# A change to a kernel

A Trainium2 kernel in Tile. Each change is traced through the code before it is run; then its result is given, and at the end why.

## The inputs

From the reference program:

~~~python
D_MODEL = 2048
BATCH = 1
SEQ = 256
DEPTH = 1
P_DIM = 256
EPS = 1e-6
NEG = -1e30
BRANCH_WIDTH = 2048
N_BRANCH = 3
A_INNER = BRANCH_WIDTH
A_HEAD_DIM = 64
A_HEADS = A_INNER // A_HEAD_DIM
A_GROUPS = 8
A_STATE = 128
A_CONV = 4
A_CONV_CH = A_INNER + 2 * A_GROUPS * A_STATE
A_CHUNK = 128
B_HEADS = 16
B_KV_HEADS = 4
B_HEAD_DIM = BRANCH_WIDTH // B_HEADS
B_KV_DIM = B_KV_HEADS * B_HEAD_DIM
CMP_LEN = 32
CMP_STRIDE = 16
CMP_HIDDEN = 256
SEL_LEN = 64
SEL_TOPK = 16
SEL_LOCAL = 2
WINDOW = 512
Q_BLOCK = 128
C_HEADS = 8
C_HEAD_DIM = BRANCH_WIDTH // C_HEADS
C_CHUNK = 128
ROPE_BASE = 10000.0
IN_SIZES = (
    A_INNER, A_INNER, A_GROUPS * A_STATE, A_GROUPS * A_STATE, A_HEADS,
    BRANCH_WIDTH, B_KV_DIM, B_KV_DIM, B_KV_DIM, B_KV_DIM, B_KV_DIM, B_KV_DIM, 3 * B_HEADS, BRANCH_WIDTH,
    BRANCH_WIDTH, BRANCH_WIDTH, BRANCH_WIDTH, BRANCH_WIDTH,
    N_BRANCH * D_MODEL,
)
IN_DIM = sum(IN_SIZES)
kernel_name = 'hybrid_ssd_nsa_retention_block'
~~~

The reference program's inputs, by name, type and shape:

~~~text
x: float32 [1, 256, 2048]
p: float32 [1, 1, 256, 256]
norm_pre: float32 [1, 2048]
norm_post: float32 [1, 2048]
w_in: float32 [1, 2048, 27728]
conv_w: float32 [1, 4, 4096]
conv_b: float32 [1, 4096]
dt_bias: float32 [1, 32]
a_log: float32 [1, 32]
d_skip: float32 [1, 32]
ssm_norm: float32 [1, 2048]
cmp_pe: float32 [1, 2, 32, 128]
cmp_w1: float32 [1, 2, 4096, 256]
cmp_w2: float32 [1, 2, 256, 128]
ret_norm: float32 [1, 2048]
w_branch: float32 [1, 3, 2048, 2048]
w_out: float32 [1, 2048, 2048]
ple_proj: float32 [1, 256, 2048]
ple_gate: float32 [1, 2048, 2048]
ple_norm: float32 [1, 2048]
~~~

## The kernel

This version passes the check below. Parts that the changes do not touch are left out, as marked.

~~~python
from contextlib import ExitStack
import numpy as np
import concourse.bass as bass
import concourse.tile as tile
from concourse import mybir
F32 = mybir.dt.float32
F32R = mybir.dt.float32r
AF = mybir.ActivationFunctionType
ALU = mybir.AluOpType
AX = mybir.AxisListType
P = 128
D = 2048
KT = D // P
T = 256
EPS = 1e-6
NEG = -1e30
CH = 512
OFF = dict(xa=0, za=2048, ba=4096, ca=5120, dta=6144, q=6176, kc=8224, vc=8736, ks=9248, vs=9760,
           kw=10272, vw=10784, gb=11296, zb=11344, qc=13392, kcc=15440, vcc=17488, zc=19536, gm=21584)
def plan():
    s = []
    def add(kind, n):
        s.extend(((kind, n), j) for j in range(4))
    def mix(a, b):
        for j in range(4):
            s.append((a, j))
            s.append((b, j))
    for kind, cnt in (("ba", 2), ("ca", 2), ("xa", 4), ("za", 4)):
        for n in range(cnt):
            add(kind, n)
            if kind == "ba" and n == 0:
                s.append((("sm", 0), 0))
    for n in range(4):
        add("gmA", n)
        add("wA", n)
    add("kc", 0)
    add("vc", 0)
    mix(("ks", 0), ("cmp", 0))
    mix(("vs", 0), ("cmp", 1))
    add("kw", 0)
    add("vw", 0)
    for n in range(4):
        add("q", n)
        add("zb", n)
    for n in range(4):
        add("gmB", n)
        add("wB", n)
    for n in range(4):
        add("qc", n)
        add("kcc", n)
        add("vcc", n)
    for n in range(4):
        add("zc", n)
    for n in range(4):
        add("gmC", n)
    for n in range(4):
        add("wC", n)
    for n in range(4):
        add("wo", n)
    s.append((("pp", 0), 0))
    s.append((("pp", 0), 1))
    for n in range(4):
        add("pg", n)
    return s
POOL = {(("pp", 0), 1), (("pg", 0), 0), (("pg", 0), 1)}
class K:
    pass
DEBUG = False
def build(ctx, tc, I, out, HB=4, WARM=10):
    nc = tc.nc
    ST = plan()
    SM = ST.index((("sm", 0), 0))
    PC = [p for p in ST if p != (("sm", 0), 0)]
    const = ctx.enter_context(tc.tile_pool(name="const", bufs=1))
    big = ctx.enter_context(tc.tile_pool(name="big", bufs=1))
    stream = ctx.enter_context(tc.tile_pool(name="stream", bufs=1))
    work = ctx.enter_context(tc.tile_pool(name="work", bufs=1))
    psum = ctx.enter_context(tc.tile_pool(name="psum", bufs=1, space=bass.MemoryType.PSUM))
    ctx.enter_context(tc.manual_schedule())
    _n = [0]
    def nm(x):
        _n[0] += 1
        return f"{x}_{_n[0]}"
    def W(tag, shape, bufs=2, dt=F32):
        return work.tile(shape, dt, name=nm(tag), tag=tag, bufs=bufs)
    def BIG(tag, shape, dt=F32):
        return big.tile(shape, dt, name=nm(tag), tag=tag, bufs=1)
    def PS(tag, shape, bufs):
        return psum.tile(shape, F32, name=nm(tag), tag=tag, bufs=bufs)
    def mmbank():
        return PS("mm", [P, CH], 3)
    def tpbank(shape):
        return PS("tp", shape, 2)
    def bgbank(shape):
        return PS("bg", shape, 3)
    mm = nc.tensor.matmul
    def mm1(o, lhsT, rhs):
        mm(o, lhsT, rhs, start=True, stop=True)
    def cp(o, i, **kw):
        nc.scalar.activation(o, i, AF.Copy, **kw)
    def tt(o, a_, b_, op, eng=None):
        (eng or nc.vector).tensor_tensor(out=o, in0=a_, in1=b_, op=op)
    def bcm(ap, n):
        return ap.unsqueeze(1).to_broadcast([ap.shape[0], n, ap.shape[1]])
    def bcl(ap, n):
        return ap.unsqueeze(2).to_broadcast([ap.shape[0], ap.shape[1], n])
    cst = const.tile([P, I["cst"].shape[1]], F32, name="cst")
    vec = const.tile([P, I["vec"].shape[1]], F32, name="vec")
    npre = const.tile([P, KT], F32, name="npre")
    nc.scalar.dma_start(npre, I["npre"])
    def views(t_, table):
        r = K()
        o = 0
        for n, shp in table:
            w = int(np.prod(shp))
            ap = t_[:, o:o + w]
            if len(shp) == 2:
                ap = ap.rearrange("p (a b) -> p a b", a=shp[0])
            setattr(r, n, ap)
            o += w
        return r
    CP = views(cst, CST)
    V = views(vec, VEC)
    ident = CP.ident
    mhalf = const.tile([P, 1], F32, name="mhalf")
    nc.vector.memset(mhalf, -0.5)
    ones = const.tile([P, 1], F32, name="ones")
    nc.vector.memset(ones, 1.0)
    def rsqrt(dst, src, n):
        w = src.shape[-1]
        t = W("rs", [P, w], 2)
        nc.vector.tensor_scalar(t, src, 1.0 / n, EPS, ALU.mult, ALU.add)
        tt(dst, t, mhalf.to_broadcast([P, w]), ALU.pow, nc.gpsimd)
    def tr(dst, src, k=P):
        nc.tensor.transpose(dst, src, ident[0:k, 0:k])
    raw, hi_, lo_ = {}, {}, {}
    NH = 2 * len(PC)
    def load(s):
        raw[s] = stream.tile([P, 4 * CH], F32, name=nm("raw"), tag="raw", bufs=3)
        if s >= 4:
            nc.sync.dma_start(raw[s], I["wst"][s])
            return
        step = 1 if s == 0 else 2
        for k in range(0, 4, step):
            kk = slice(4 * s + k, 4 * s + k + step)
            nc.sync.dma_start(xtr[:, kk, :], I["xT"][:, kk, :])
            nc.sync.dma_start(raw[s][:, k * CH:(k + step) * CH], I["wst"][s][:, k * CH:(k + step) * CH])
    def split_hi(h):
        hi_[h] = stream.tile([P, 2 * CH], F32R, name=nm("hi"), tag="hi", bufs=HB)
        cp(hi_[h], raw[h // 2][:, (h % 2) * 2 * CH:(h % 2 + 1) * 2 * CH])
    def split_lo(h):
        lo_[h] = stream.tile([P, 2 * CH], F32R, name=nm("lo"), tag="lo", bufs=HB)
        tt(lo_[h], raw[h // 2][:, (h % 2) * 2 * CH:(h % 2 + 1) * 2 * CH], hi_[h].bitcast(F32), ALU.subtract,
           nc.gpsimd if PC[h // 2] in POOL and h % 2 else None)
    xh = BIG("xh", [P, KT, T], F32R)
    xl = BIG("xl", [P, KT, T], F32R)
    xtr = BIG("yh", [P, KT, T])
    xsq = BIG("yl", [P, KT, T])
    ssq = BIG("y", [P, 2, T])
    wz = W("u1", [P, CH], 2, mybir.dt.bfloat16)
    nc.vector.memset(wz, 0.0)
    wps = bgbank([P, CH])
    for i in range(WARM):
        mm(wps, wz[:, 0:P], wz, start=True, stop=True)
    def first_split(h):
        hi_[h] = stream.tile([P, 2 * CH], F32R, name=nm("hi"), tag="hi", bufs=HB)
        lo_[h] = stream.tile([P, 2 * CH], F32R, name=nm("lo"), tag="lo", bufs=HB)
        for k in range(2):
            kk = 2 * h + k
            cp(xh[:, kk, :], xtr[:, kk, :], scale=npre[:, kk:kk + 1])
            nc.vector.scalar_tensor_tensor(xl[:, kk, :], xtr[:, kk, :], npre[:, kk:kk + 1], xh[:, kk, :].bitcast(F32),
                                           ALU.mult, ALU.subtract)
            r = raw[h // 2][:, ((h % 2) * 2 + k) * CH:((h % 2) * 2 + k + 1) * CH]
            sl = slice(k * CH, (k + 1) * CH)
            cp(hi_[h][:, sl], r)
            tt(lo_[h][:, sl], r, hi_[h][:, sl].bitcast(F32), ALU.subtract)
    rstd = const.tile([P, 2], F32, name="rstd")
    rsc = const.tile([P, 2], F32, name="rsc")
    qsc = const.tile([P, 2, 8], F32, name="qsc")
    ksc = const.tile([P, 2, 8], F32, name="ksc")
    strir = const.tile([P, P], F32R, name="strir")
    rk = [rstd[:, t:t + 1] for t in range(2)]
    def square(h):
        nc.scalar.activation(xsq[:, 2 * h:2 * h + 2, :], xtr[:, 2 * h:2 * h + 2, :], AF.Square)
        if h:
            tt(ssq, xsq[:, 0:2, :] if h == 1 else ssq, xsq[:, 2 * h:2 * h + 2, :], ALU.add, nc.gpsimd)
    def g_stats():
        ps = bgbank([P, 2])
        for t in range(2):
            for i in range(2):
                mm(ps[:, t:t + 1], ssq[:, i, t * P:(t + 1) * P], ones, start=i == 0, stop=i == 1)
        yield
        rsqrt(rstd, ps, D)
        nc.vector.tensor_scalar_mul(rsc, rstd, 128.0 ** -0.5)
        for t in range(2):
            nc.vector.tensor_scalar_mul(qsc[:, t, :], CP.xi[:, t, :], rk[t])
            nc.vector.tensor_scalar_mul(ksc[:, t, :], CP.gneg[:, t, :], rk[t])
        cp(strir, CP.stri)
    sg = const.tile([P, 2, 48], F32, name="sg")
    dt = const.tile([P, 2, 32], F32, name="dt")
    a = const.tile([P, 2, 32], F32, name="a")
    ahl = const.tile([P, 2, 2, 32], F32R, name="ahl")
    dend = const.tile([P, 32], F32, name="dend")
    eacs = const.tile([P, 32], F32, name="eacs")
    S = K()
    S.ev = {}
    done = set()
    def sm_load():
        S.wsr = stream.tile([P, KT, 80], F32, name="wsr", tag="raw", bufs=3)
        nc.sync.dma_start(S.wsr, I["ws"])
    def sm_split():
        S.ws = BIG("mg", [P, 2, KT, 80], F32R)
        cp(S.ws[:, 0], S.wsr)
        tt(S.ws[:, 1], S.wsr, S.ws[:, 0].bitcast(F32), ALU.subtract)
    def sm_mm():
        S.smp = mmbank()
        for k in range(KT):
            for i, (x_, w_) in enumerate(((xh, 0), (xh, 1), (xl, 0))):
                mm(S.smp[0:80, 0:T], S.ws[:, w_, k, :], x_[:, k, :], start=(k == 0 and i == 0),
                   stop=(k == KT - 1 and i == 2))
    def g_small():
        yield
        sT = W("u1", [80, T], 2)
        cp(sT, S.smp[0:80, 0:T])
        yield
        pst = tpbank([P, 2, 80])
        for t in range(2):
            tr(pst[:, t, :], sT[:, t * P:(t + 1) * P], 80)
        yield
        v = W("dtv", [P, 2, 32], 1)
        for t in range(2):
            nc.vector.scalar_tensor_tensor(v[:, t, :], pst[:, t, 0:32], rk[t], V.dtb, ALU.mult, ALU.add)
            nc.scalar.activation(sg[:, t, :], pst[:, t, 32:80], AF.Sigmoid, scale=rk[t])
        e = W("dte", [P, 2, 32], 1)
        nc.vector.scalar_tensor_tensor(e, v, -1.0, v, ALU.mult, ALU.min)
        nc.scalar.activation(e, e, AF.Exp)
        ea = W("dta", [P, 32], 1)
        nc.scalar.activation(ea, V.alog, AF.Exp)
        z = W("dtz", [P, 2, 32], 1)
        nc.vector.tensor_scalar_add(z, e, 2.0)
        nc.vector.reciprocal(z, z)
        nc.vector.tensor_mul(z, z, e)
        w2 = W("dtw", [P, 2, 32], 1)
        nc.vector.tensor_mul(w2, z, z)
        pl = W("dtp", [P, 2, 32], 1)
        nc.vector.tensor_scalar_mul(pl, w2, 1.0 / 17.0)
        for c in (15, 13, 11, 9, 7, 5, 3):
            nc.vector.scalar_tensor_tensor(pl, pl, 1.0 / c, w2, ALU.add, ALU.mult)
        nc.vector.scalar_tensor_tensor(pl, pl, 1.0, z, ALU.add, ALU.mult)
        nc.vector.tensor_scalar_max(v, v, 0.0)
        nc.vector.scalar_tensor_tensor(dt, pl, 2.0, v, ALU.mult, ALU.add)
        for t in range(2):
            nc.vector.scalar_tensor_tensor(a[:, t, :], ea, -1.0, dt[:, t, :], ALU.mult, ALU.mult)
        cp(ahl[:, 0], a)
        tt(ahl[:, 1], a, ahl[:, 0].bitcast(F32), ALU.subtract)
        for _ in range(5):
            yield
        ps = bgbank([P, 2, 32])
        mm1(ps[:, 0, :], CP.stri, a[:, 0, :])
        mm1(ps[:, 1, :], CP.tri, a[:, 1, :])
        yield
        nc.scalar.activation(dend, ps[:, 0, :], AF.Exp)
        nc.scalar.activation(eacs, ps[:, 1, :], AF.Exp)
    def evac_raw(ps, scale):
        r = W("ev", [P, CH], 4)
        cp(r, ps, scale=scale)
        return r
    def to_T(rows, pair):
        tp = tpbank([P, 2, T])
        for jj in range(2):
            for t in range(2):
                c0 = (2 * pair + jj) * P
                tr(tp[:, jj, t * P:(t + 1) * P], rows[t][:, c0:c0 + P])
        return tp
    def evs(kind, n):
        return [S.ev[kind, n, t] for t in range(2)]
    def conv_ct(cv, tp, ct, jj):
        nc.scalar.activation(cv[:, jj, :], tp[:, jj, :], AF.Identity, scale=V.cw[:, ct, 3:4], bias=V.cb[:, ct:ct + 1])
        for j in (2, 1, 0):
            sh = 3 - j
            nc.vector.scalar_tensor_tensor(cv[:, jj, sh:], tp[:, jj, :T - sh], V.cw[:, ct, j:j + 1], cv[:, jj, sh:],
                                           ALU.mult, ALU.add)
    def g_ba(n):
        if n == 0:
            S.BC = BIG("yl", [P, 16, T])
            S.misc = BIG("mg", [P, 2, D])
            S.y = BIG("y", [P, 2, D])
            S.Bn = S.misc[:, 1, 0:1024].rearrange("p (g n) -> p g n", g=8)
        rows = evs("ba", n)
        yield from conv4(rows, 16 + 4 * n, S.BC[:, 4 * n:4 * n + 4, :])
        tp = tpbank([P, 4, P])
        for g in range(4):
            tr(tp[:, g, :], S.BC[:, 4 * n + g, 0:P])
        yield
        cp(S.Bn[:, 4 * n:4 * n + 4, :], tp)
    def conv4(rows, ct0, dest):
        for pr in range(2):
            tp = to_T(rows, pr)
            yield
            cv = W("u1", [P, 2, T], 2)
            for jj in range(2):
                conv_ct(cv, tp, ct0 + 2 * pr + jj, jj)
            if pr == 1:
                yield
                yield
            nc.scalar.activation(dest[:, 2 * pr:2 * pr + 2, :], cv, AF.Silu)
            yield
        yield
        yield
    def g_ca(n):
        rows = evs("ca", n)
        yield from conv4(rows, 24 + 4 * n, S.BC[:, 8 + 4 * n:12 + 4 * n, :])
        S.CB = S.misc[:, 0, :].rearrange("p (c g l) -> p c g l", c=2, g=8)
        for c in range(2):
            csl = slice(c * P, (c + 1) * P)
            ps = bgbank([P, 4, P])
            for g in range(4):
                mm1(ps[:, g, :], S.BC[:, 4 * n + g, csl], S.BC[:, 8 + 4 * n + g, csl])
            yield
            tt(S.CB[:, c, 4 * n:4 * n + 4, :], ps, bcm(CP.tri, 4), ALU.mult)
            if c == 0:
                yield
    def g_xa(n):
        rows = evs("xa", n)
        hsl = slice(8 * n, 8 * n + 8)
        ysl = slice(n * CH, (n + 1) * CH)
        yv = [S.y[:, c, ysl] for c in range(2)]
        yvh = [v.rearrange("p (h d) -> p h d", h=8) for v in yv]
        xs = [W("u2", [P, 2, T], 2) for _ in range(2)]
        asg = {}
        Ms = {}
        def prep(c, gi):
            if gi == 0:
                asg[c, gi] = [W("u4", [P, 4, P], 2, F32R) for _ in range(2)]
            else:
                g_ = W("gate", [P, 2, 4, P], 1, F32R)
                asg[c, gi] = [g_[:, 0], g_[:, 1]]
            g4 = 4 * (2 * n + gi)
            for i in range(2):
                tt(asg[c, gi][i], bcl(ahl[:, i, c, g4:g4 + 4].bitcast(F32), P), bcm(CP.tri, 4), ALU.mult, nc.gpsimd)
        def seg(c, gi):
            p_ = bgbank([P, 4, P])
            for i in range(2):
                mm(p_, strir, asg[c, gi][i], start=i == 0, stop=i == 1)
            return p_
        def decay(c, gi, p_):
            M = Ms[c, gi] = W("u5", [P, 4, P], 2)
            nc.scalar.activation(M, p_, AF.Exp)
            tt(M, M, bcm(S.CB[:, c, 2 * n + gi, :], 4), ALU.mult)
        def ydiag(c):
            yd = bgbank([P, CH])
            for gi in range(2):
                for h in range(4):
                    hh = gi * 4 + h
                    mm1(yd[:, hh * 64:(hh + 1) * 64], Ms[c, gi][:, h, :], xdt[c][:, hh, :])
            return yd
        def back(c):
            tp = tpbank([P, CH])
            for j in range(4):
                tr(tp[:, j * P:(j + 1) * P], xs[j // 2][:, j % 2, c * P:(c + 1) * P])
            return tp.rearrange("p (h d) -> p h d", h=8)
        def back_post(c, tph):
            xd = W("u3", [P, 8, 64], 4)
            tt(xd, tph, bcl(dt[:, c, hsl], 64), ALU.mult)
            tt(yvh[c], tph, bcl(V.dsk[:, hsl], 64), ALU.mult)
            return xd
        for pr in range(2):
            tp = to_T(rows, pr)
            yield
            if pr == 1:
                nc.scalar.activation(xs[0], cv, AF.Silu)
            cv = W("u1", [P, 2, T], 2)
# ... lines 373 to 416 left out
        tt(yv[1], yv[1], tmp.rearrange("p h d -> p (h d)"), ALU.add, nc.gpsimd)
        done.add(("xa", n))
    def ev_z(ps, kind, n, t):
        assert (("xa", n) if kind == "za" else ("vcc", n)) in done
        sz = W("ev", [P, CH], 4)
        nc.scalar.activation(sz, ps, AF.Silu, scale=rk[t])
        ysl = S.y[:, t, n * CH:(n + 1) * CH]
        tt(ysl, ysl, sz, ALU.mult)
    def put_T(tp, hi, lo, ct, gain):
        if gain is None:
            cp(hi[:, ct:ct + 2, :], tp)
            tt(lo[:, ct:ct + 2, :], tp, hi[:, ct:ct + 2, :].bitcast(F32), ALU.subtract)
            return
        for jj in range(2):
            c = ct + jj
            cp(hi[:, c, :], tp[:, jj, :], scale=gain[:, c:c + 1])
            nc.vector.scalar_tensor_tensor(lo[:, c, :], tp[:, jj, :], gain[:, c:c + 1], hi[:, c, :].bitcast(F32),
                                           ALU.mult, ALU.subtract)
    def y_tiles():
        S.yh = BIG("yh", [P, KT, T], F32R)
        S.yl = BIG("yl", [P, KT, T], F32R)
    def g_z(kind, n, gain):
        if n == 0:
# ... lines 440 to 442 left out
        for pr in range(2):
            tp = to_T([S.y[:, t, n * CH:(n + 1) * CH] for t in range(2)], pr)
            yield
            put_T(tp, S.yh, S.yl, 4 * n + 2 * pr, gain)
            if kind == "za":
                jk = W("u6", [P, CH], 2)
# ... lines 449 to 451 left out
        if kind == "za" and n == 3:
            s2 = W("s2", [P, 2], 1)
            nc.vector.tensor_reduce(s2, S.ssA, AX.X, ALU.add)
            S.rA = const.tile([P, 2], F32, name="rA")
            rsqrt(S.rA, s2, D)
    def g_k(kind):
        rows = evs(kind, 0)
        if kind == "ks":
            S.k2 = BIG("yh", [P, 2, 4, 2, T], F32R)
        b = 0 if kind == "ks" else 1
        for pr in range(2):
            tp = to_T(rows, pr)
# ... lines 464 to 469 left out
    def g_cmpin(i):
        rows = evs("kc" if i == 0 else "vc", 0)
        kcT = W("gate", [P, 4, T], 1)
        for pr in range(2):
# ... lines 474 to 477 left out
        if i == 0:
            S.blk = [BIG("yl", [P, 32, 120], F32R), None]
            S.w2 = W("u2", [P, 2, 2, P], 2)
            nc.sync.dma_start(S.w2, I["w2"])
            S.sid = W("u2", [P, P], 2)
            nc.sync.dma_start(S.sid, I["sid"])
        else:
            S.blk[1] = BIG("y", [P, 32, 120], F32R)
        bl = S.blk[i]
        prev = None
        for l0 in (0, 8, 16, 24, None):
            yield
            cur = None
            if l0 is not None:
                bf = W("u1", [P, 8, 4, 15], 2)
                m, lo = divmod(l0, 16)
                src = kcT.rearrange("p g (j l) -> p g l j", l=16)[:, :, lo:lo + 8, m:m + 15]
                for g in range(4):
                    tt(bf[:, :, g, :], src[:, g], bcl(V.pe[:, i, l0:l0 + 8], 15), ALU.add, nc.gpsimd)
# ... lines 497 to 502 left out
            yield
        done.add(("cmpin", i))
    def cmp_mm(i, j, h):
        assert ("cmpin", i) in done
        if j == 0 and h == 0:
            S.cacc = bgbank([P, CH])
        H = 2 * PC.index((("cmp", i), j)) + h
        for l4 in range(4):
            l = 8 * j + 4 * h + l4
            for q, w_ in enumerate((hi_[H], lo_[H])):
                mm(S.cacc[0:120, 0:256], S.blk[i][:, l, :], w_[:, l4 * 256:(l4 + 1) * 256],
                   start=(l == 0 and q == 0), stop=(l == 31 and q == 1))
    def g_cmpout(i):
        ps = S.cacc
# ... lines 517 to 544 left out
        S.vc2 = W("vc2", [48, 4, P], 1, F32R)
        cp(S.vc2, op[0:48])
        tt(S.vc2[32:48], op[32:48], S.vc2[32:48].bitcast(F32), ALU.subtract)
    def g_q(g):
# ... lines 549 to 552 left out
        if g == 0:
            S.y = BIG("y", [P, 16, T])
        prs = {}
        pcs = {}
        sgs = [sg[:, t, :].rearrange("p (h b) -> p h b", b=3) for t in range(2)]
        def q_post(pr, tp):
            sl = slice(2 * pr, 2 * pr + 2)
            cp(qh[:, sl, :], tp)
            nc.vector.tensor_copy(qT[pr], tp)
            tt(ql[pr], tp, qh[:, sl, :].bitcast(F32), ALU.subtract)
        def cmp_scores(t):
            sc = bgbank([P, 4, 16])
            for r in range(4):
                mm1(sc[:, r, :], qT[r // 2][:, r % 2, t * P:(t + 1) * P], S.kc2[:, g * 32:g * 32 + 16])
            return sc
        def cmp_soft1(t, sc):
            ss = W("ss", [P, 4, 16], 2)
            tt(ss, sc, bcm(CP.cadd[:, t, :], 4), ALU.add)
            mx = W("mx", [P, 4], 2)
            nc.vector.tensor_reduce(mx, ss, AX.X, ALU.max)
            tt(ss, ss, bcl(mx, 16), ALU.subtract)
            nc.scalar.activation(ss, ss, AF.Exp)
            return ss
        def cmp_soft2(t, ss):
            sm = W("sm", [P, 4], 2)
            nc.vector.tensor_reduce(sm, ss, AX.X, ALU.add)
            nc.vector.reciprocal(sm, sm)
            tt(sm, sm, sgs[t][:, 4 * g:4 * g + 4, 0], ALU.mult)
            tt(ss, ss, bcm(CP.cmul[:, t, :], 4), ALU.mult)
            pc = W("pc", [P, 4, 48], 1)
            tt(pc[:, :, 0:16], ss, bcl(sm, 16), ALU.mult)
            pch = W("pch", [P, 4, 16], 1, F32R)
            cp(pch, pc[:, :, 0:16])
# ... lines 586 to 589 left out
        def cmp_T(pc):
            tpc = tpbank([48, 4, P])
            for r in range(4):
                tr(tpc[:, r, :], pc[:, r, :])
            return tpc
        def cmp_Tpost(t, tpc):
            pcs[t] = W("u5", [48, 4, P], 2, F32R)
            cp(pcs[t], tpc)
        def scores(t, r):
            nk = (t + 1) * P
            s2 = bgbank([P, 2, nk])
            q1, q2 = qh[:, r, t * P:(t + 1) * P], ql[r // 2][:, r % 2, t * P:(t + 1) * P]
            for i, (q_, j) in enumerate(((q1, 0), (q1, 1), (q2, 0))):
                mm(s2, q_, S.k2[:, j, g, :, 0:nk], start=i == 0, stop=i == 2)
            return s2
# ... lines 605 to 617 left out
        def soft2(t, r):
            pr_, sm2 = prs[t, r]
            nc.vector.reciprocal(sm2, sm2)
            tt(sm2, sm2, sgs[t][:, 4 * g + r, 1:3], ALU.mult)
            for b in range(2):
                nc.vector.tensor_scalar_mul(pr_[:, b, :], pr_[:, b, :], sm2[:, b:b + 1])
        def pT(t, b, kt):
            tp = tpbank([P, 4, P])
            for r in range(4):
                tr(tp[:, r, :], prs[t, r][0][:, b, kt * P:(kt + 1) * P])
            return tp
        def pT_post(tp):
            ph = W("u1", [P, 4, P], 2, F32R)
            pl = W("u2", [P, 4, P], 2, F32R)
            cp(ph, tp)
            tt(pl, tp, ph.bitcast(F32), ALU.subtract)
            return ph, pl
        def o_mm(ob, b, kt, p2, start):
            for i, (a_, b_) in enumerate(((0, 0), (0, 1), (1, 0))):
                mm(ob, S.v2[:, a_, b, kt, g * P:(g + 1) * P], p2[b_], start=start and i == 0, stop=False)
        def o_end(t, ob):
            mm(ob, S.vc2[:, g, :], pcs[t], start=False, stop=True)
        def o_evac(t, ob):
            cp(S.y[:, 4 * g:4 * g + 4, t * P:(t + 1) * P], ob)
# ... lines 642 to 723 left out
    def g_zb(n):
# ... lines 725 to 733 left out
        y_tiles()
        for c in range(0, KT, 2):
            cp(S.yh[:, c:c + 2, :], S.y[:, c:c + 2, :])
            tt(S.yl[:, c:c + 2, :], S.y[:, c:c + 2, :], S.yh[:, c:c + 2, :].bitcast(F32), ALU.subtract)
            if c == 6:
                yield
                yield
    def ev_rot(ps, kind, n, t):
        tab = qsc if kind == "qc" else ksc
        rot = W("u3", [P, 2, 2, P], 4)
        t1 = W("u1", [P, 2, 2, P], 2)
# ... lines 745 to 753 left out
    def g_vcc(n):
        if n == 0:
            S.y = BIG("y", [P, 2, D])
        for h in range(2):
            hd = 2 * n + h
# ... lines 759 to 768 left out
            for c in range(2):
                for d in range(2):
                    mm(sp[:, 0:2, :] if c == 0 else sp[:, 2, :], kT[:, d, c * P:(c + 1) * P], qT[:, d, c * P:],
                       start=d == 0, stop=d == 1)
            yield
# ... lines 774 to 795 left out
            if h == 0:
                yield
        done.add(("vcc", n))
    def ev_w(ps, br, n, t):
        sl = slice(n * CH, (n + 1) * CH)
        g = S.gate[n][:, t, :]
        if br == "A":
            if n == 0 and t == 0:
                S.mg = BIG("mg", [P, 2, D])
            nc.vector.scalar_tensor_tensor(S.mg[:, t, sl], ps, S.rA[:, t:t + 1], g, ALU.mult, ALU.mult)
        else:
            tmp = W("u6", [P, CH], 2)
            tt(tmp, ps, g, ALU.mult)
            tt(S.mg[:, t, sl], S.mg[:, t, sl], tmp, ALU.add, nc.gpsimd)
    def ev_gm(ps, br, n, t):
        if t == 0:
            if n == 0:
                S.gate = {}
            if br == "C":
                if n == 0:
                    S.gC = BIG("y", [P, 2, D])
                S.gate[n] = S.gC[:, :, n * CH:(n + 1) * CH]
            else:
                S.gate[n] = W("gate", [P, 2, CH], 1)
        nc.scalar.activation(S.gate[n][:, t, :], ps, AF.Sigmoid, scale=rk[t])
    def g_wC(n):
        if n == 0:
            S.mh = BIG("xh", [P, KT, T], F32R)
            S.ml = BIG("xl", [P, KT, T], F32R)
        yield
        yield
        for pr in range(2):
            tp = to_T([S.mg[:, t, n * CH:(n + 1) * CH] for t in range(2)], pr)
            yield
            put_T(tp, S.mh, S.ml, 4 * n + 2 * pr, None)
            if pr == 0:
                yield
        done.add(("mT", n))
    def wo_begin():
        S.x1 = BIG("mg", [P, 2, D])
        S.xr = BIG("y", [P, 2, D])
        for t in range(2):
            nc.sync.dma_start(S.xr[:, t, :], I["xn"][t])
        S.gn = []
# ... lines 840 to 842 left out
        S.pT = W("u1", [P, 2, T], 2)
        nc.sync.dma_start(S.pT, I["pT"])
        S.ph = W("u4", [P, 2, T], 2, F32R)
        S.pl = W("u4", [P, 2, T], 2, F32R)
# ... lines 847 to 850 left out
    def p_split():
        cp(S.ph, S.pT)
        tt(S.pl, S.pT, S.ph.bitcast(F32), ALU.subtract)
    def ev_wo(ps, n, t):
# ... lines 855 to 857 left out
        tt(S.x1[:, t, sl], ps, S.gn[n], ALU.mult)
        if n == 1 and t == 0:
            p_split()
        if n == 3:
# ... lines 862 to 866 left out
    def tot(ss, t, dst):
        s = W("tot", [P, 1], 2)
        nc.vector.tensor_reduce(s, ss[:, t, :], AX.X, ALU.add)
        rsqrt(dst[:, t:t + 1], s, D)
    def x1_sum(t, n):
        sl = slice(n * CH, (n + 1) * CH)
        nc.vector.scalar_tensor_tensor(S.x1[:, t, sl], S.x1[:, t, sl], S.r1[:, t:t + 1], S.xr[:, t, sl],
                                       ALU.mult, ALU.add)
    def x1_T(t, n):
        tp = tpbank([P, 4, P])
        for j in range(4):
            tr(tp[:, j, :], S.x1[:, t, n * CH + j * P:n * CH + (j + 1) * P])
        return tp
    def x1_put(t, n, tp):
        hv = S.x1h[:, 4 * n:4 * n + 4, t * P:(t + 1) * P]
        cp(hv, tp)
        tt(S.x1l[:, 4 * n:4 * n + 4, t * P:(t + 1) * P], tp, hv.bitcast(F32), ALU.subtract)
    def x1_sq(t):
        for n in range(4):
            jk = W("u6", [P, CH], 2)
            nc.scalar.activation(jk, S.x1[:, t, n * CH:(n + 1) * CH], AF.Square, accum_out=S.ss2[:, t, n:n + 1])
        tot(S.ss2, t, S.r2)
    def g_fin():
        S.x1h = BIG("yh", [P, KT, T], F32R)
        S.x1l = BIG("yl", [P, KT, T], F32R)
        for _ in range(6):
            yield
# ... lines 894 to 900 left out
            if t == 0:
                yield
                yield
        yield
        x1_sq(0)
        yield
        yield
        x1_sq(1)
    def pp_begin():
        S.e = BIG("xh", [P, 2, D])
        S.pn = BIG("xl", [P, D])
        nc.sync.dma_start(S.pn, I["plen"])
    def ev_pp(ps, u):
        n, t = divmod(u, 2)
        cp(S.e[:, t, n * CH:(n + 1) * CH], ps)
    def pp_mm(u):
        n, t = divmod(u, 2)
        H = 2 * PC.index((("pp", 0), 0)) + n
        ps = mmbank()
        tsl = slice(t * P, (t + 1) * P)
        for k in range(2):
            sl = slice(k * CH, (k + 1) * CH)
            for i, (x_, w_) in enumerate(((S.ph, hi_), (S.ph, lo_), (S.pl, hi_))):
                mm(ps, x_[:, k, tsl], w_[H][:, sl], start=(k == 0 and i == 0), stop=(k == 1 and i == 2))
        return ps
    def ev_pg(ps, n, t):
        sl = slice(n * CH, (n + 1) * CH)
        g = W("ev", [P, CH], 4)
        nc.scalar.activation(g, ps, AF.Sigmoid, scale=S.r2[:, t:t + 1])
        tt(g, g, S.e[:, t, sl], ALU.mult)
        jk = W("u6", [P, CH], 2)
        nc.scalar.activation(jk, g, AF.Square, accum_out=S.ss3[:, t, n:n + 1])
        tt(S.e[:, t, sl], g, S.pn[:, sl], ALU.mult)
        if n == 3:
            tot(S.ss3, t, S.r3)
            for m in range(4):
                ms = slice(m * CH, (m + 1) * CH)
                nc.vector.scalar_tensor_tensor(S.e[:, t, ms], S.e[:, t, ms], S.r3[:, t:t + 1], S.x1[:, t, ms],
                                               ALU.mult, ALU.add)
                nc.sync.dma_start(out[t * P:(t + 1) * P, ms], S.e[:, t, ms])
    def evac(ch, ps, t):
        kind, n = ch
        if kind in ("ba", "ca", "xa", "kc", "vc", "ks", "kw", "vcc"):
            S.ev[kind, n, t] = evac_raw(ps, rk[t])
        elif kind == "q":
            S.ev[kind, n, t] = evac_raw(ps, rsc[:, t:t + 1])
        elif kind in ("vs", "vw"):
            if kind == "vs" and t == 0:
                S.v2 = BIG("yl", [P, 2, 2, 2, CH], F32R)
            b = 0 if kind == "vs" else 1
            hi = S.v2[:, 0, b, t, :]
            cp(hi, ps, scale=rk[t])
            nc.vector.scalar_tensor_tensor(S.v2[:, 1, b, t, :], ps, rk[t], hi.bitcast(F32), ALU.mult, ALU.subtract)
        elif kind in ("qc", "kcc"):
            S.ev[kind, n, t] = ev_rot(ps, kind, n, t)
        elif kind == "zb":
            S.ev[kind, n, t] = W("ev", [P, CH], 4)
            nc.scalar.activation(S.ev[kind, n, t], ps, AF.Silu, scale=rk[t])
        elif kind in ("za", "zc"):
            ev_z(ps, kind, n, t)
        elif kind[:2] == "gm":
            ev_gm(ps, kind[2], n, t)
        elif kind in ("wA", "wB", "wC"):
            ev_w(ps, kind[1], n, t)
        elif kind == "wo":
            ev_wo(ps, n, t)
        elif kind == "pg":
            ev_pg(ps, n, t)
    def after(ch):
        kind, n = ch
        f = {"ba": lambda: g_ba(n), "ca": lambda: g_ca(n), "xa": lambda: g_xa(n), "za": lambda: g_z("za", n, V.ssm),
             "kc": lambda: g_cmpin(0), "vc": lambda: g_cmpin(1), "ks": lambda: g_k("ks"), "kw": lambda: g_k("kw"),
             "q": lambda: g_q(n), "zb": lambda: g_zb(n), "vcc": lambda: g_vcc(n),
             "zc": lambda: g_z("zc", n, V.ret), "wC": lambda: g_wC(n)}.get(kind)
        if f:
            queue.append(f())
    def lhs(kind):
        if kind in ("wA", "wB", "wC"):
            return S.yh, S.yl
        if kind == "wo":
            return S.mh, S.ml
        if kind == "pg":
            return S.x1h, S.x1l
        return xh, xl
    queue = []
    def step(g):
        try:
            next(g)
            return True
        except StopIteration:
            queue.remove(g)
            return False
    def drain():
        if queue and DEBUG:
            print("drained", [q_.__name__ for q_ in queue])
        while queue:
            step(queue[0])
    acc = {}
    slots = []
    i = 0
    while i < len(ST):
        ch, j = ST[i]
        if ch[0] == "sm":
            slots.append(("sm",))
            i += 1
        elif ch[0] == "cmp":
            for h in range(2):
                slots.append(("cmp", ch[1], j, h))
            i += 1
        elif ch[0] == "pp":
            slots.extend(("pp", 4 * j + u) for u in range(4))
            i += 1
        elif ch in (("wo", 3), ("pg", 3)) and j == 2 or ch == ("pg", 0) and j == 0:
            for t in range(2):
                for d in range(2):
                    slots.append(("mm", ch, [(j + d, h, t) for h in range(2)]))
            i += 2
        elif j == 3:
            for t in range(2):
                slots.append(("mm", ch, [(j, h, t) for h in range(2)]))
            i += 1
        else:
            for h in range(2):
                slots.append(("mm", ch, [(j, h, t) for t in range(2)]))
            i += 1
    def halves(sl):
        if sl[0] == "sm":
            return []
        if sl[0] == "cmp":
            return [2 * PC.index((("cmp", sl[1]), sl[2])) + sl[3]]
        if sl[0] == "pp":
            return [2 * PC.index((("pp", 0), 0)) + sl[1] // 2]
        return [2 * PC.index((sl[1], j)) + h for j, h, t in sl[2]]
    uses = [halves(sl) for sl in slots]
    last_use = {}
    for i, u in enumerate(uses):
        for h in u:
            last_use[h] = i
    def products(ch, j, h, t):
        H_, L_ = lhs(ch[0])
        if j == 0 and h == 0:
            acc[ch, t] = mmbank()
        ps = acc[ch, t]
        tsl = slice(t * P, (t + 1) * P)
        hh = 2 * PC.index((ch, j)) + h
        for k in range(2):
            wh, wl = (w[hh][:, k * CH:(k + 1) * CH] for w in (hi_, lo_))
            kk = 4 * j + 2 * h + k
            mm(ps, H_[:, kk, tsl], wh, start=(kk == 0), stop=False)
            mm(ps, H_[:, kk, tsl], wl, start=False, stop=False)
            mm(ps, L_[:, kk, tsl], wh, start=False, stop=(kk == KT - 1))
    nxt = K()
    nxt.load, nxt.hi, nxt.lo = 0, 0, 0
    for s in range(3):
        load(s)
        nxt.load += 1
    def ahead(i, need):
        cur = max([h for u in uses[:i + 1] for h in u], default=-1)
        while nxt.load < len(PC):
            s = nxt.load
            if s == 4 and nxt.lo >= 4 and "sm" not in done:
                sm_load()
                nc.sync.dma_start(cst, I["cst"])
                nc.sync.dma_start(vec, I["vec"])
                done.add("sm")
            if nxt.lo < 2 * (s - 1 if s in (4, 5) else s - 2) or s == 6 and "sm split" not in done:
                break
            load(s)
            nxt.load += 1
        if need is not None:
            top_hi = top_lo = need
        else:
            top_hi, top_lo = cur + 3, cur + 2
        while nxt.hi < NH and nxt.hi <= top_hi and nxt.hi // 2 < nxt.load:
            h = nxt.hi
            if h < 8:
                if h > top_lo:
                    break
                first_split(h)
                nxt.lo = h + 1
            else:
                if need is None and last_use[h - HB] > i:
                    break
                split_hi(h)
            nxt.hi += 1
        while nxt.lo < nxt.hi and nxt.lo <= top_lo:
            split_lo(nxt.lo)
            nxt.lo += 1
    evq = []
    def flush():
        while evq:
            e = evq.pop(0)
            if e[0] == "pp":
                ev_pp(e[1], e[2])
                continue
            ch, t = e
            evac(ch, acc.pop((ch, t)), t)
            if t == 1:
                after(ch)
    for i, sl in enumerate(slots):
        if uses[i]:
            ahead(i - 1, max(uses[i]))
        if sl[0] == "mm" and sl[1] in (("wA", 0), ("wB", 0), ("wC", 0)) and sl[2][0][:2] == (0, 0):
            drain()
        if sl[0] == "mm" and sl[1] == ("wo", 0):
            if sl[2][0][:2] == (0, 0):
                wo_begin()
            if sl[2][0][0] == 3:
                assert ("mT", 3) in done
        st = None
        if i == 7:
            st = g_stats()
            next(st)
        g = None
        while queue and g is None:
            g = queue[0]
            if not step(g):
                g = None
        if sl[0] == "mm":
            for j, h, t in sl[2]:
                products(sl[1], j, h, t)
        elif sl[0] == "cmp":
            cmp_mm(*sl[1:])
        elif sl[0] == "sm":
            sm_mm()
        elif sl[0] == "pp":
            if sl[1] == 0:
                pp_begin()
            pps = pp_mm(sl[1])
        if st:
            next(st, None)
        flush()
        if g:
            step(g)
        if sl[0] == "sm":
            queue.append(g_small())
        if sl[0] == "cmp" and sl[2] == 3 and sl[3] == 1:
            queue.append(g_cmpout(sl[1]))
        if sl[0] == "pp":
            evq.append(("pp", pps, sl[1]))
        if sl[0] == "mm":
            for j, h, t in sl[2]:
                if j == 3 and h == 1:
                    evq.append((sl[1], t))
        ahead(i, None)
        if i < 7:
            square(i)
            if i == 6:
                square(7)
                sm_split()
                done.add("sm split")
    drain()
    flush()
CST = [("ident", (P,)), ("tri", (P,)), ("stri", (P,)), ("cos", (2, P)), ("sin", (2, P)),
       ("causal", (P,)), ("cadd", (2, 16)), ("cmul", (2, 16)), ("xi", (2, 8)), ("gneg", (2, 8))]
VEC = [("ssm", (16,)), ("ret", (16,)), ("cw", (32, 4)), ("cb", (32,)), ("dtb", (32,)), ("alog", (32,)),
       ("dsk", (32,)), ("pe", (2, 32))]
_lg = np.log1p(-np.exp2(-5.0 - np.arange(8)))
def constants():
    i = np.arange(P)
    c = {}
    c["ident"] = np.eye(P)
    c["tri"] = i[:, None] <= i[None, :]
    c["stri"] = i[:, None] > i[None, :]
    inv = np.float32(10000.0) ** (-np.arange(0, 256, 2, dtype=np.float32) / np.float32(256))
    pos = np.arange(T, dtype=np.float32)
    ang = (pos[:, None] * inv[None, :]).astype(np.float32)
    c["cos"] = np.cos(ang).reshape(2, P, P).transpose(1, 0, 2)
    c["sin"] = np.sin(ang).reshape(2, P, P).transpose(1, 0, 2)
    tt = np.arange(T).reshape(2, P).T
    c["causal"] = np.where(i[None, :] <= i[:, None], 0.0, NEG)
    n = np.arange(16)
    ok = (n * 16 + 31)[None, None, :] <= tt[:, :, None]
    c["cadd"] = np.where(ok, 0.0, NEG)
    c["cmul"] = ok
    c["xi"] = np.exp(_lg * (tt[:, :, None] + 1.0))
    c["gneg"] = np.exp(-_lg * (tt[:, :, None] + 1.0)) / 16.0
    return np.ascontiguousarray(
        np.concatenate([np.asarray(c[k], np.float64).reshape(P, -1) for k, _ in CST], 1).astype(np.float32))
def stacked_identity():
    sid = np.zeros((P, P))
    for g in range(4):
        for n in range(15):
            sid[g * 15 + n, g * 32 + n] = sid[60 + g * 15 + n, g * 32 + n] = 1
    return sid.astype(np.float32)
def layout(inputs):
    f = {k: np.asarray(v) for k, v in inputs.items()}
    w_in = f["w_in"][0]
    def cols(x):
        return x.reshape(-1, P).T
    def rep(x):
        return np.broadcast_to(x[None, :], (P, x.shape[0]))
    def block(w):
        return w.reshape(4, 4, P, CH).transpose(0, 2, 1, 3).reshape(4, P, 4 * CH)
    def chunk(kind, n):
        sl = slice(n * CH, (n + 1) * CH)
        if kind[:2] == "gm":
            o = OFF["gm"] + D * "ABC".index(kind[2]) + n * CH
            return w_in[:, o:o + CH]
        if kind in ("wA", "wB", "wC"):
            return f["w_branch"][0, "ABC".index(kind[1])][:, sl]
        if kind == "wo":
            return f["w_out"][0][:, sl]
        if kind == "pg":
            return f["ple_gate"][0][:, sl]
        o = OFF[kind] + n * CH
        w = w_in[:, o:o + CH]
        if kind in ("qc", "kcc"):
            w = w.reshape(D, 2, P, 2).transpose(0, 1, 3, 2).reshape(D, CH)
        return w
    ST = plan()
    ST.remove((("sm", 0), 0))
    wst = np.empty((len(ST), P, 4 * CH), np.float32)
    cache = {}
    for s, (ch, j) in enumerate(ST):
        if ch[0] == "cmp":
            w = f["cmp_w1"][0, ch[1]].reshape(4, 8, P, 256)[j]
            wst[s] = w.transpose(1, 0, 2).reshape(P, 2048)
        elif ch[0] == "pp":
            w = f["ple_proj"][0][:, j * 1024:(j + 1) * 1024].reshape(2, P, 2, CH)
            wst[s] = w.transpose(1, 2, 0, 3).reshape(P, 2048)
        else:
            if ch not in cache:
                cache[ch] = block(chunk(*ch))
            wst[s] = cache[ch][j]
    ws = np.concatenate([w_in[:, OFF["dta"]:OFF["dta"] + 32], w_in[:, OFF["gb"]:OFF["gb"] + 48]], 1)
    v = {"ssm": cols(f["ssm_norm"][0]), "ret": cols(f["ret_norm"][0]),
         "cw": f["conv_w"][0].reshape(4, 32, P).transpose(2, 1, 0), "cb": cols(f["conv_b"][0]),
         "dtb": rep(f["dt_bias"][0]), "alog": rep(f["a_log"][0]), "dsk": rep(f["d_skip"][0]),
         "pe": f["cmp_pe"][0].transpose(2, 0, 1)}
    x = f["x"][0]
    return {
        "wst": wst,
        "ws": np.ascontiguousarray(ws.reshape(KT, P, 80).transpose(1, 0, 2)),
        "xT": np.ascontiguousarray(x.T.reshape(KT, P, T).transpose(1, 0, 2)),
        "xn": np.ascontiguousarray(x.reshape(2, P, D)),
        "pT": np.ascontiguousarray(f["p"][0, 0].T.reshape(2, P, T).transpose(1, 0, 2)),
        "npost": np.ascontiguousarray(rep(f["norm_post"][0])),
        "plen": np.ascontiguousarray(rep(f["ple_norm"][0])),
        "w2": np.ascontiguousarray(f["cmp_w2"][0].reshape(2, 2, P, P).transpose(2, 0, 1, 3)),
        "sid": stacked_identity(),
        "npre": np.ascontiguousarray(cols(f["norm_pre"][0])),
        "vec": np.ascontiguousarray(np.concatenate([v[k].reshape(P, -1) for k, _ in VEC], 1)),
        "cst": constants(),
    }
def kernel(**inputs):
    import concourse.bacc as bacc
    from concourse.bass_utils import run_bass_kernel_spmd
    arrays = layout(inputs)
    nc = bacc.Bacc("TRN2", target_bir_lowering=False, num_devices=1)
    I = {n: nc.dram_tensor(n, a.shape, mybir.dt.from_np(a.dtype), kind="ExternalInput").ap() for n, a in arrays.items()}
    out = nc.dram_tensor("out_0_dram", (T, D), F32, kind="ExternalOutput").ap()
    with tile.TileContext(nc, schedule_with_timeline_sim=True) as tc:
        with ExitStack() as ctx:
            build(ctx, tc, I, out)
    r = run_bass_kernel_spmd(nc, [arrays], core_ids=[0])
    return r.results[0]["out_0_dram"].reshape(1, T, D)
~~~

## The check

Each version is built for the chip and then run in the instruction-level simulator with its race detector on. The run must end, and the outputs must be finite and agree with the reference within bounds. A version can fail by a data race, a semaphore race, a deadlock, NaN or inf, wrong values, a read of memory that it has not written, or a refusal by the build. The simulator fills memory that was never written with NaN and refuses most reads of bytes that still belong to an earlier tile. Tile gives a tile its slot at its first write; tiles of one tag take their slots in the order in which the code first writes them, while other ready work may be reordered; a deadlock over slots is found when the kernel is built.

## Change 1, to the kernel above

~~~diff
--- before.py
+++ after.py
@@ -28,7 +28,7 @@
     for kind, cnt in (("ba", 2), ("ca", 2), ("xa", 4), ("za", 4)):
         for n in range(cnt):
             add(kind, n)
-            if kind == "ba" and n == 0:
+            if kind == "ba" and n == 1:
                 s.append((("sm", 0), 0))
     for n in range(4):
         add("gmA", n)
@@ -1058,13 +1058,14 @@
         cur = max([h for u in uses[:i + 1] for h in u], default=-1)
         while nxt.load < len(PC):
             s = nxt.load
-            if s == 4 and nxt.lo >= 4 and "sm" not in done:
-                sm_load()
+            if s == 4 and "cst" not in done:
                 nc.sync.dma_start(cst, I["cst"])
                 nc.sync.dma_start(vec, I["vec"])
-                done.add("sm")
-            if nxt.lo < 2 * (s - 1 if s in (4, 5) else s - 2) or s == 6 and "sm split" not in done:
+                done.add("cst")
+            if nxt.lo < 2 * (s - 1 if s in (SM - 1, SM) else s - 2) or s == SM + 1 and "sm split" not in done:
                 break
+            if s == SM - 1:
+                sm_load()
             load(s)
             nxt.load += 1
         if need is not None:
@@ -1087,6 +1088,7 @@
             split_lo(nxt.lo)
             nxt.lo += 1
     evq = []
+    SLSM = slots.index(("sm",))
     def flush():
         while evq:
             e = evq.pop(0)
@@ -1130,6 +1132,14 @@
         if st:
             next(st, None)
         flush()
+        if i < 7:
+            square(i)
+        if i == 6:
+            square(7)
+        ahead(i, None)
+        if i == SLSM - 2:
+            sm_split()
+            done.add("sm split")
         if g:
             step(g)
         if sl[0] == "sm":
@@ -1142,13 +1152,6 @@
             for j, h, t in sl[2]:
                 if j == 3 and h == 1:
                     evq.append((sl[1], t))
-        ahead(i, None)
-        if i < 7:
-            square(i)
-            if i == 6:
-                square(7)
-                sm_split()
-                done.add("sm split")
     drain()
     flush()
 CST = [("ident", (P,)), ("tri", (P,)), ("stri", (P,)), ("cos", (2, P)), ("sin", (2, P)),
~~~

### Trace

1. Hunks in order.
 - `plan()`: the small chunk `("sm", 0)` moves from after `ba` 0 to after `ba` 1, so `SM` goes from 4 to 8. `PC` order and `wst` rows are unchanged.
 - `ahead`, first part: the `cst`/`vec` DMAs are issued at `s == 4` under a new key `"cst"`, without the `nxt.lo >= 4` term.
 - `ahead`, gate: the constants become `SM - 1`, `SM`, `SM + 1`. `sm_load()` (tag `raw`, 3 slots) moves to just before `load(SM - 1)`.
 - `SLSM = slots.index(("sm",))` is new.
 - Main loop: `square`, `ahead(i, None)` and `sm_split()` (tag `mg`, 1 slot) now come after `flush()` and before `step(g)`. `sm_split` runs at `i == SLSM - 2`.
 - The old block at the loop's end is removed.

2. Slot numbers. A chunk gives two slots for each of j = 0, 1, 2 and two more for j = 3, so 8. `ba` 0 fills slots 0 to 7, `ba` 1 fills 8 to 15, and `sm` is slot 16. Hence `SLSM` = 16 and `sm_split` runs at i = 14. Before the change `sm` was slot 8 and the split ran at i = 6, also two ahead.

3. Is the `raw` ring still consistent? Write order is raw0 to raw6, `wsr`, raw7, raw8, raw9. With three slots, raw6 takes slot 0, `wsr` takes slot 1 (after raw4), raw7 takes slot 2 (after raw5), raw8 takes slot 0 (after raw6), raw9 takes slot 1 (after `wsr`).
 For s = 7 the gate is `nxt.lo >= 2 * 6` = 12, which covers the halves of raw4 (8, 9) and raw5 (10, 11). For s = 8 it is 14, which covers raw6 (12, 13). For s = 9 the gate demands `"sm split"`, whose instructions read `wsr`. For s = 10 it is 16, which covers raw7. `sm_load()` follows the `break` and precedes the increment, so it runs once. The ring closes.

4. Is every half loaded when needed? At the end of slot 9, cur = 9 and `top_lo` = 11, giving lo = 12. Load 7 therefore goes out in the `ahead(9, 10)` call of slot 10. At slot 11, cur = 11 gives lo = 14, and load 8 goes out at slot 12. Half 16, first needed at slot 17, belongs to raw8. Load 9 goes out at slot 15, after the split at 14, and half 18 is first needed at slot 19. No missing key appears.

5. Do the early `cst`/`vec` DMAs matter? Once lo reaches 2, load 3 is issued and then s = 4 sends both. They are sole writes to const tiles with no earlier reader, and `"cst"` prevents a repeat. The first readers (`g_stats` at slot 7, for `CP.xi`) come later in the code. This closes.

6. Do the moved squares read loaded data? `square(6)` and `square(7)` at i = 6 read `xtr` chunks 12 to 15, which belong to load 3. Slot 6 uses halves 6 and 7 of raw3, so load 3 was issued before. `square(7)` precedes `g_stats` at slot 7, so `ssq` is complete. This closes.

7. Now tag `mg`, which has one slot. It is shared by `S.ws = BIG("mg", [P, 2, KT, 80], F32R)` in `sm_split` and `S.misc = BIG("mg", [P, 2, D])` in `g_ba(0)`. Which is written first, and does the first finish before the second is written?
 `ba` 0's t = 0 is queued in `evq` at slot 6 and t = 1 at slot 7. Slot 8's `flush()` evacuates t = 1 and `after` appends `g_ba(0)`. The queue pick in slot 8 came earlier, so stepping starts at slot 9, with two steps per slot.

8. Steps of `g_ba(0)`, counting yields through `conv4`:
 - slot 9: `to_T` for pr 0; then `conv_ct` and the Silu into `S.BC`.
 - slot 10: `to_T` for pr 1; then `conv_ct` and the first extra yield.
 - slot 11: second extra yield; then Silu and yield.
 - slot 12: the two trailing yields of `conv4`.
 - slot 13: the `tr(tp[:, g, :], ...)` transposes; then `cp(S.Bn[:, 4 * n:4 * n + 4, :], tp)` and the end.
 `S.Bn` is a view of `S.misc`, so the first write of `S.misc` falls in slot 13.

9. `sm_split()` comes in slot 14, one slot later. Its `cp(S.ws[:, 0], S.wsr)` is the first write of the new `mg` tile while `S.misc` holds the only slot. Is `S.misc` finished by then? No. `g_ba(1)` is appended at slot 16's flush and writes `S.Bn[:, 4:8, :]` after that. `g_ca` writes `S.CB`, another view of `S.misc`. `decay` in `g_xa` reads `S.CB`. All of these follow slot 14.

10. Could program order let the later accesses run ahead? The `cp` into `S.ws` is a ScalarE activation, and `S.Bn`'s second `cp` is a later ScalarE activation. The Trainium skill's page on the PSUM buffer states that the ScalarE queue is strict FIFO, and `tc.manual_schedule()` is in force. So ScalarE waits at `S.ws` for the release of `S.misc`, and that release needs an activation standing behind it in the same queue. The circle also runs through PE: `sm_mm` in slot 16 reads `S.ws`, and `g_ba(1)`'s transposes are issued on PE after it.

11. How did the passing order escape? `S.ws` was written at i = 6 and last read by `sm_mm` in slot 8. `S.misc` was first written in slot 13, so the slot had a finished owner. The new timing reverses the two tiles, and `S.misc` is long-lived.

12. Remaining place: PSUM tag `mm`. `smp` takes a bank in slot 16 beside `ba` 1's pair, and t = 0 was evacuated at slot 15 with t = 1 evacuated in slot 16's flush. That relation is unchanged. Moving `ahead` before `step(g)` only changes issue order, with tile dependencies still tracked. The omitted part of `g_xa` is not needed for the finding, because `decay` is printed.

13. Weighing: the ring, loads, constants and squares close. The `mg` order is certain on every schedule, since slots are given at first write and tiles of one tag keep code order. `S.ws` waits for a release that can only follow `S.ws` itself. The forecast is a deadlock over the `mg` slot, found when the kernel is built, before any value is wrong.

Verdict before the run: it deadlocks (chance of passing: 3 in 100).

### Result

The version deadlocked.

~~~text
DeadlockException: Deadlock detected!
Tile mg_69_523 (needed by I-524, InstActivation from kernel.py::100) is waiting for a slot of tag 'mg' of pool 'big' (bufs=1); all of that tag's slots are held by mg_47_381.
Tile raw_72_530 (needed by I-531, InstDMACopy from kernel.py::141) is waiting for a slot of tag 'raw' of pool 'stream' (bufs=3); all of that tag's slots are held by raw_70_526, raw_71_528, wsr_414.
If the tiles on a line above must be live at the same time, raise bufs= for their tag or give some of them another tag.
  line 1256, in kernel: with tile.TileContext(nc, schedule_with_timeline_sim=True) as tc:
~~~

## Trying a fix

Steps 7 to 10 found it: `mg_69_523` is `S.ws`, `mg_47_381` is `S.misc`, and `raw_72_530` waits behind `wsr_414`, whose split is stuck. Splitting earlier only reverses the circle; `S.ws` needs another tag, and `yh` is idle after `xtr`.

~~~diff
--- before.py
+++ after.py
@@ -210,5 +210,5 @@
         nc.sync.dma_start(S.wsr, I["ws"])
     def sm_split():
-        S.ws = BIG("mg", [P, 2, KT, 80], F32R)
+        S.ws = BIG("yh", [P, 2, KT, 80], F32R)
         cp(S.ws[:, 0], S.wsr)
         tt(S.ws[:, 1], S.wsr, S.ws[:, 0].bitcast(F32), ALU.subtract)
~~~

`xtr` has its last readers by slot 7, `S.ws` lives from slot 14 to `sm_mm` in slot 16, and the next printed `yh` tile follows later. Its 10240 bytes per partition fit the tag's 16384, so space does not grow. `g_small` should read `smp` near slot 22, before slot 25 can reuse that bank. A left-out early use of `yh` is the small remaining risk. Chance of passing: 91 in 100.

The patched version passed the check.

The run confirms the patch, though not on a chip. It cures the build's deadlock by moving `S.ws` to `yh`; nothing of the change is given up. "Splitting earlier only reverses the circle" does not follow: with `sm_split()` at slot 12, `cp(S.Bn...)` would wait for `sm_mm`, whose inputs and earlier PE work need no later activation. No run tried that, so another tag is not shown to be the sole cure.

## Why change 1 failed

The deciding rule is Tile's: a tile takes its slot at its first write and keeps it until its accessors are done. Tag `mg` has one slot, and `tc.manual_schedule()` puts ScalarE's later `S.misc` accesses behind the first write of `S.ws`. Before the change, `sm_split()` ran at `i == 6` and `sm_mm` at slot 8, so `S.ws` was finished before `S.misc` was written.

On a chip. The build stops while the instructions are being ordered, so no program exists and nothing reaches a chip.

The trace in hindsight. Steps 7 to 10 decided it: the slot-by-slot count of `g_ba(0)` put the first write of `S.misc` at slot 13, one before the split. Recounted, that holds.

Step 3 is false in "raw9 takes slot 1 (after `wsr`)". The names `mg_69`, `raw_70`, `raw_71` and `raw_72` follow without a gap. At the end of slot 14 `nxt.lo` is 18, so `ahead(14, 15)` issues loads 9, 10 and 11 in that order. Loads 9 and 10 got slots while `wsr` still held its own; load 11 waits. Step 3's "The ring closes", which step 13 repeats, missed this second blocked tile, a consequence of the first. In the patched version the split can run, so that wait ends.

The cause of the deadlock rests on no left-out line.

To carry over. When a change moves the first write of a tile in a one-slot tag, list the other tiles of that tag by first write and last access in code order. A tile that now starts between another's first write and its later accesses deadlocks the build when any of those accesses must follow the new tile's first write, through an engine's queue, as here, or through a dependency.
